# A change to a kernel

A Trainium2 kernel in Tile. Each change is traced through the code before it is run; then its result is given, and at the end why.

## The inputs

From the reference program:

~~~python
D_MODEL = 1024
BATCH = 1
SEQ = 1024
DEPTH = 2
N_MIXERS = 2
N_ATTN_LAYERS = (DEPTH + 1) // 2
N_HGRN_LAYERS = DEPTH // 2
ATTN_HEAD_DIM = 64
ATTN_HEADS = D_MODEL // ATTN_HEAD_DIM
DILATED_PATTERNS = ((128, 1), (512, 4), (2048, 16))
N_GROUPS = len(DILATED_PATTERNS)
ROPE_THETA = 10000.0
HGRN_EXPAND = 128
HGRN_HEADS = D_MODEL // HGRN_EXPAND
HGRN_DK = HGRN_EXPAND
HGRN_DV = D_MODEL // HGRN_HEADS
HGRN_CHUNK = 64
D_FF = 4 * D_MODEL
LN_EPS = 1e-5
RMS_EPS = 1e-6
DEEPNORM_ALPHA = (2 * DEPTH) ** 0.25
DEEPNORM_BETA = (8 * DEPTH) ** -0.25
kernel_name = 'hybrid_dilated_attn_hgrn2_deepnorm'
F32 = jnp.float32
_drawn_inputs = setup_inputs
def setup_inputs(seed: int = 0) -> dict:
    key = jax.random.key(seed)
    ks = jax.random.split(key, 13)
    d_attn_in = N_GROUPS * 3 * ATTN_HEADS * ATTN_HEAD_DIM
    d_attn_out = ATTN_HEADS * ATTN_HEAD_DIM
    d_hgrn_in = 2 * HGRN_HEADS * HGRN_DK + HGRN_HEADS * HGRN_DV
    d_hgrn_out = HGRN_HEADS * HGRN_DV
    nrm = lambda k, shape, scale: jax.random.normal(k, shape, F32) * scale
    return {
        'x': nrm(ks[0], (BATCH, SEQ, D_MODEL), 1.0),
        'attn_w_in': nrm(ks[1], (N_ATTN_LAYERS, D_MODEL, d_attn_in), D_MODEL ** -0.5),
        'attn_w_out': nrm(ks[2], (N_ATTN_LAYERS, d_attn_out, D_MODEL), d_attn_out ** -0.5 * DEEPNORM_BETA),
        'hgrn_w_in': nrm(ks[3], (N_HGRN_LAYERS, D_MODEL, d_hgrn_in), D_MODEL ** -0.5),
        'hgrn_w_out': nrm(ks[4], (N_HGRN_LAYERS, d_hgrn_out, D_MODEL), d_hgrn_out ** -0.5 * DEEPNORM_BETA),
        'hgrn_norm_g': 1.0 + nrm(ks[5], (N_HGRN_LAYERS, d_hgrn_out), 0.02),
        'lb_logits': nrm(ks[6], (DEPTH, HGRN_HEADS * HGRN_DK), 0.1),
        'ln_mix_g': 1.0 + nrm(ks[7], (DEPTH, D_MODEL), 0.02),
        'ln_mix_b': nrm(ks[8], (DEPTH, D_MODEL), 0.02),
        'ln_ffn_g': 1.0 + nrm(ks[9], (DEPTH, D_MODEL), 0.02),
        'ln_ffn_b': nrm(ks[10], (DEPTH, D_MODEL), 0.02),
        'ffn_w_up': nrm(ks[11], (DEPTH, D_MODEL, D_FF), D_MODEL ** -0.5),
        'ffn_w_down': nrm(ks[12], (DEPTH, D_FF, D_MODEL), D_FF ** -0.5 * DEEPNORM_BETA),
    }
def setup_inputs(seed=0):
    import zlib
    import numpy as np
    out = dict(_drawn_inputs(seed))
    spreads = {}
    factors = {'hgrn_norm_g': 60.239, 'lb_logits': 8.0}
    for name, (base, spread) in spreads.items():
        noise = np.random.default_rng([zlib.crc32(name.encode()), seed]).standard_normal(out[name].shape)
        drawn = base * np.exp(spread * noise) if base else spread * noise
        out[name] = __import__('jax').numpy.asarray(drawn.astype(out[name].dtype))
    for name, factor in factors.items():
        out[name] = (out[name] * factor).astype(out[name].dtype)
    return out
~~~

## The kernel

This version passes the check below. Parts that the changes do not touch are left out, as marked.

~~~python
import math
from contextlib import ExitStack
import concourse.bass as bass
import concourse.tile as tile
from concourse import mybir
from concourse.masks import make_identity
from concourse._compat import with_exitstack
F32 = mybir.dt.float32
F32R = mybir.dt.float32r
U8 = mybir.dt.uint8
AF = mybir.ActivationFunctionType
ALU = mybir.AluOpType
AX = mybir.AxisListType
P = 128
D = 1024
S = 1024
NK = D // P
# ... lines 18 to 20 left out
GORD = (2, 1, 0)
NG = 3
FF = 4096
NFF = FF // P
ALPHA = 4 ** 0.25
LN_EPS = 1e-5
# ... lines 27 to 35 stand in the diff
NAHEAD = 8
NSTAY = 4
LATE = 2
LOADUP = 6
SPLITUP = 3
HOLD = 5
# ... lines 42 to 45 left out
LOADW = 8
SPLITW = 5
UNIT0 = 3
KEEP = {9: 2, 11: 3, 13: 4, 15: 5, 18: 6}
RESIDENT = 2
MIX = ((20, 21, 21, 24, 25, 30, 31, 32, 33, 33, 34, 35, 35, 36),
# ... lines 52 to 58 stand in the diff
    ctx: ExitStack,
    tc: tile.TileContext,
    x: bass.AP,
    xT: bass.AP,
    w_attn: bass.AP,
    w_attn_out: bass.AP,
# ... lines 65 to 76 left out
    masks: bass.AP,
    cmask: bass.AP,
    smask: bass.AP,
    bsel: bass.AP,
    out: bass.AP,
):
# ... lines 83 to 89 stand in the diff
    def U(name, dt=F32):
        return up.tile([P, 1024], dt, name=name, tag="u")
    def bank(tag, name):
        return ps.tile([P, 512], F32, name=name, tag=tag, bufs={"mm": 3, "s": 2, "pt": 2, "o": 1}[tag])
    def small(shape, name, bufs=4, dt=F32):
        return sp.tile(shape, dt, name=name, tag=name, bufs=bufs)
    act = nc.scalar.activation
    class in_order:
        def __init__(self, engines):
            self.engines = engines
        def __enter__(self):
            self.first = len(nc.cur_bb.bb.instructions)
        def __exit__(self, *_):
            before = {}
            for i in list(nc.cur_bb.bb.instructions)[self.first:]:
                if i.engine in self.engines:
                    if i.engine in before:
                        tc.add_manual_dep(i, before[i.engine], mybir.DependencyInfo(
                            mybir.DependencyClass.NoSync, mybir.DependencyReason.DATA), reason="in_order")
                    before[i.engine] = i.name
# ... lines 110 to 118 left out
    def split(raw, hi, lo):
        act(hi, raw, AF.Copy)
        nc.vector.tensor_sub(lo, raw, hi.bitcast(F32))
    def w_load(ap, name):
        raw = U(name + "r")
        nc.sync.dma_start(raw, ap)
        hi = U(name + "h", F32R)
        lo = U(name + "l", F32R)
        split(raw, hi, lo)
        return hi, lo
    class XT:
        def __init__(self, name):
            self.hi = [U(name + "h", F32R) for _ in range(NK // 2)]
            self.lo = [U(name + "l", F32R) for _ in range(NK // 2)]
        def h(self, k, c=slice(0, 512)):
            return self.hi[k // 2][:, (k % 2) * 512 + c.start:(k % 2) * 512 + c.stop]
        def l(self, k, c=slice(0, 512)):
            return self.lo[k // 2][:, (k % 2) * 512 + c.start:(k % 2) * 512 + c.stop]
    def new_xT(half, name):
        return XT(name)
    def proj(w, xs):
        wh = w[0].rearrange("p (k c) -> p k c", c=P)
        wl = w[1].rearrange("p (k c) -> p k c", c=P)
        o = bank("mm", "pmm")
        for k in range(NK):
            nc.tensor.matmul(o, wh[:, k], xs.h(k), start=k == 0, stop=False)
            nc.tensor.matmul(o, wh[:, k], xs.l(k), start=False, stop=False)
            nc.tensor.matmul(o, wl[:, k], xs.h(k), start=False, stop=k == NK - 1)
        return o
    def rows(ps_t, a, w, t, dm, ks, start, stop):
        n = len(ks)
        for i, k in enumerate(ks):
            ah, al = a[k]
            wh, wl = w[k][:2]
            c = slice(dm * 512, dm * 512 + 512)
# ... lines 154 to 160 left out
    def ln_math(z, gB, bB, store=None):
        st = small([P, 2, 6], "lnst")
        for i in range(2):
            nc.vector.bn_stats(st[:, i], z[:, i * 512:(i + 1) * 512])
        mv = small([P, 2], "lnmv")
        nc.vector.bn_aggr(mv, st)
# ... lines 167 to 174 left out
        if store is not None:
            for i in range(2):
                c = slice(i * 512, i * 512 + 512)
# ... lines 178 to 182 left out
    def z_tr(z):
        out_ = []
        for j in range(2):
            pt = bank("pt", "lnpt")
# ... lines 187 to 189 left out
            out_.append(pt)
        return out_
    def put(his, los, src, c, eng=None):
        src = src.rearrange("p (k c) -> p k c", c=P)
        for i in range(2):
            hi = his[i].rearrange("p (k c) -> p k c", c=512)[:, :, c]
            lo = los[i].rearrange("p (k c) -> p k c", c=512)[:, :, c]
            act(hi, src[:, 2 * i:2 * i + 2], AF.Copy)
            (eng or nc.vector).tensor_sub(lo, src[:, 2 * i:2 * i + 2], hi.bitcast(F32))
    def ln_tr(t, z, xs):
        x_ = xs[t // 4]
        c = slice((t % 4) * P, (t % 4) * P + P)
        for j, pt in enumerate(z_tr(z)):
            put(x_.hi[2 * j:2 * j + 2], x_.lo[2 * j:2 * j + 2], pt, c)
    class Fast:
# ... lines 205 to 215 left out
        def keep(self, n, t):
# ... lines 217 to 219 left out
        def add(self, t, z):
            half, c = t // 4, slice((t % 4) * P, (t % 4) * P + P)
            first = not self.seen or self.seen[0] == half
            self.seen.append(half)
            v, g = nc.vector, nc.gpsimd
            p0, p1 = z_tr(z)
            def scratch(n):
                return wp.tile([P, 512], F32, name=f"fs{n}", tag="p" if n % 2 else "pts")
# ... lines 228 to 234 left out
            if first:
                a, b = ("11", "21") if half == 0 else ("12", "22")
                act(self.keep(a, t), p0, AF.Copy)
                act(self.keep(b, t), p1, AF.Copy)
                return
            t1, t2, t3, t4 = (scratch(n) for n in (1, 2, 3, 4))
            if half == 1:
# ... lines 242 to 244 left out
                g.tensor_sub(t1, w12, self.keep("11", t))
# ... lines 246 to 248 left out
                g.tensor_sub(t4, self.keep("21", t), t2)
            else:
                b22 = self.keep("22", t)
                v.tensor_sub(t1, self.keep("12", t), p0)
                g.tensor_sub(t3, b22, self.keep("12", t))
# ... lines 254 to 259 left out
    def parts_of(src, name):
        t = U(name, F32R)
        split(src, t[:, 0:512], t[:, 512:1024])
        return t
    def attention(pre, hc):
# ... lines 265 to 267 left out
        groups = [units[i:i + 2] for i in range(0, len(units), 2)]
# ... lines 269 to 271 left out
        pairs = [[(block(u, 1), block(u, 0)) for u in us] + [(block(us[0], 2), block(us[1], 2))] for us in groups]
        ORDA = (2, 1, 6, 7, 4, 5, 3)
        seq = [(gi, i, j) for gi in range(len(groups)) for i in ORDA for j in range(3)]
        L, R = slice(0, 512), slice(512, 1024)
        xtd = dp.tile([7, 2, P, 2048], F32, name="xtd")
        opT, xr, xc = {}, {}, {}
        def load_x(b, q, cs=(slice(0, 1024),)):
            half, k0 = int(b[1]) - 1, (int(b[0]) - 1) * 2048 + q * 1024
            xr.setdefault(b, []).append(U("x" + b))
# ... lines 281 to 286 left out
        def make_T(i):
# ... lines 288 to 296 left out
            src = xc.pop(src) if src == "T3" or src == "T4" else xc[src] if src in xc else xr[src]
            hi = [U("xh", F32R) for _ in range(2)]
            lo = [U("xl", F32R) for _ in range(2)]
            for q in range(2):
                if i == 2:
                    for c in (L, R):
                        split(src[q][:, c], hi[q][:, c], lo[q][:, c])
                else:
                    split(src[q], hi[q], lo[q])
            return hi, lo
        def keep_T(m):
            for n, part in enumerate(opT[m]):
                for q in range(2):
                    nc.sync.dma_start(xtd[ORDA[m] - 1, n][:, q * 1024:(q + 1) * 1024], part[q].bitcast(F32))
        def get_T(m, n):
            if m >= 7 * len(groups):
# ... lines 313 to 326 left out
        raw, H = {}, {}
        def load_w(n):
            if n >= len(seq):
                return
            gi, i, j = seq[n]
            for half in {1: (0,), 2: (0,), 6: (0, 1), 7: (0, 1), 3: (0, 1), 5: (1,), 4: (1,)}[i]:
                if (gi, j, half) not in raw:
                    raw[gi, j, half] = U("w" + "ab"[half])
                    nc.sync.dma_start(raw[gi, j, half], w_attn[pairs[gi][j][half]])
# ... lines 336 to 340 left out
        def split_w_(n):
            if n >= len(seq):
                return
            gi, i, j = seq[n]
            v = nc.vector
            a = [raw[gi, j, half][:, c] if (gi, j, half) in raw else None for half in (0, 1) for c in (L, R)]
            if i == 6:
                t = U("wc")
                s1, s2 = comb[gi, j] = t[:, L], t[:, R]
# ... lines 350 to 353 left out
            elif i == 4:
                s2 = comb[gi, j][1]
                v.tensor_sub(s2, raw[gi, j, 0][:, R], s2)
            src = a[{2: 1, 1: 0, 7: 2, 4: 3}[i]] if i in (2, 1, 7, 4) else comb[gi, j][0 if i == 5 else 1]
# ... lines 358 to 361 left out
        def low_w(n):
            if n in lows:
                v = nc.vector
                v.tensor_sub(H[n][:, R], lows.pop(n), H[n][:, L].bitcast(F32))
# ... lines 366 to 373 left out
        def constants2():
            selw = wp.tile([P, 512], F32, name="selw", tag="p")[:, :NG * P]
# ... lines 376 to 384 left out
        def rope(e, g, nm):
            rot = U("rot")
            for b4 in range(4):
                o = (b4 ^ 1) * 32
                nc.sync.dma_start(rot[b4 * 32:b4 * 32 + 32, :], e[o:o + 32, :])
            qT = U(nm)
# ... lines 391 to 397 stand in the diff
            def vtrans():
                vn = U("vn")
                for j in range(2):
                    pt = bank("pt", "vpt")
                    for i in range(4):
                        b = j * 4 + i
                        nc.tensor.transpose(pt[:, i * P:(i + 1) * P], vT[:, b * P:(b + 1) * P], ident)
                    act(vn[:, j * 512:(j + 1) * 512], pt, AF.Copy)
                st["vn"] = vn
            def qk(b0):
                sb = [bank("s", "s").rearrange("p (b k) -> p b k", b=2) for _ in range(2)]
                for j in range(2):
                    b = b0 + j
                    prev = has_prev(b)
                    n = 256 if prev else 128
                    k0 = (b - 1 if prev else b) * P
                    for h in range(2):
                        nc.tensor.matmul(sb[h][:, j, :n], qT[h * HD:(h + 1) * HD, b * P:(b + 1) * P],
                                         kT[h * HD:(h + 1) * HD, k0:k0 + n], start=True, stop=True,
                                         skip_group_check=True)
                for j in range(2):
                    b = b0 + j
                    prev = has_prev(b)
                    n = 256 if prev else 128
                    m = mask[:, 0:256] if prev else (mask[:, 256:384] if g == 2 else mask[:, 128:256])
                    p = wp.tile([P, 2, 256], F32, name="p", tag="p")
                    for h in range(2):
                        nm = sS[:, 0, h, b:b + 1]
                        nc.vector.tensor_tensor_reduce(p[:, h, :n], sb[h][:, j, :n], m, -0.125, 3.0e38,
                                                       op0=ALU.add, op1=ALU.min, accum_out=nm)
                    for h in range(2):
                        act(p[:, h, :n], p[:, h, :n], AF.Exp, bias=sS[:, 0, h, b:b + 1], scale=-1.0,
                            accum_out=sS[:, 1, h, b:b + 1])
                    st["p", b] = p
            def ptr(b):
                p = st.pop(("p", b))
                nb = 2 if has_prev(b) else 1
                pt = bank("pt", "ppt")
                for h in range(2):
                    for i in range(nb):
                        nc.tensor.transpose(pt[:, (h * nb + i) * P:(h * nb + i + 1) * P],
                                            p[:, h, i * P:(i + 1) * P], ident)
                pts = wp.tile([P, 512], F32, name="pts", tag="pts")
                act(pts[:, :2 * nb * P], pt[:, :2 * nb * P], AF.Copy)
# ... lines 442 to 448 stand in the diff
                for i in range(nb):
                    kb = b - nb + 1 + i
                    for h in range(2):
                        nc.tensor.matmul(o[h * HD:(h + 1) * HD, (b % 4) * P:(b % 4 + 1) * P],
                                         st["vn"][:, kb * P + h * HD:kb * P + (h + 1) * HD],
                                         pts[:, (h * nb + i) * P:(h * nb + i + 1) * P],
                                         start=i == 0, stop=i == nb - 1, skip_group_check=True)
                if b % 4 == 3:
                    hb = b // 4
                    d = DIL[g]
                    if d == 1:
                        act(og[:, hb * 512:(hb + 1) * 512], o, AF.Copy)
                    else:
# ... lines 462 to 467 stand in the diff
                [lambda: pv(0), lambda: pv(1), lambda: qk(4), lambda: ptr(2), lambda: ptr(3)],
                [lambda: pv(2), lambda: pv(3), lambda: qk(6), lambda: ptr(4), lambda: ptr(5)],
                [lambda: pv(4), lambda: pv(5), lambda: ptr(6), lambda: ptr(7)],
                [lambda: pv(6), lambda: pv(7)],
            ]
        def combine_tr(pr, g, sS, ml):
            pt = bank("pt", "mpt")
            nc.tensor.transpose(pt[:32, 0:P], sS.rearrange("p w a b -> p (w a b)"), ident)
            sr = small([32, P], "sr", 2)
            act(sr, pt[:32, 0:P], AF.Copy)
            yield
            md = mdram[pr, g]
            nc.sync.dma_start(md.rearrange("w h (b q) -> (w h b) q", q=P), sr)
            yield
# ... lines 482 to 490 left out
            yield
        def combine(pr, ml):
# ... lines 493 to 504 left out
            yield
# ... lines 506 to 509 left out
            yield
# ... lines 511 to 513 left out
            fh = wp.tile([P, 512], F32R, name="fh", tag="p")[:16, :NG * P].rearrange("p (g t) -> p g t", t=P)
            fl = wp.tile([P, 512], F32R, name="fl", tag="pts")[:16, :NG * P].rearrange("p (g t) -> p g t", t=P)
            act(fh, l, AF.Copy)
            yield
            v.tensor_sub(fl, l, fh.bitcast(F32))
            yield
            for g in range(NG):
                for i, f in enumerate((fh, fl)):
# ... lines 522 to 524 left out
            yield
        def combine_mul(pr, og, hb):
            c = slice(hb * 512, hb * 512 + 512)
            acc = og[0]
            for g in GORD:
                fb = bank("pt", "fb")
                nc.tensor.matmul(fb, sel[:, g * P:(g + 1) * P], frow[:, c], start=True, stop=True)
                nc.vector.tensor_mul(og[g][:, c], og[g][:, c], fb)
                yield
            nc.vector.tensor_add(og[2][:, c], og[2][:, c], og[1][:, c])
            nc.vector.tensor_add(acc[:, c], acc[:, c], og[2][:, c])
            yield
            if hb:
                if pr < SPILL[0]:
                    nc.sync.dma_start(ond[0, pr], acc)
                    oN.append(ond[0, pr])
                else:
                    oN.append(acc)
            yield
        oN = []
        fill = {}
        def at(slot, f):
            fill.setdefault(slot, []).append(f)
        ep, acc, part = {}, {}, {}
        ml, ogs = {}, {}
# ... lines 550 to 554 left out
        def product(n):
            gi, i, j = seq[n]
            begin, end = i in (2, 1, 5), i in (2, 4, 3)
            if begin:
                acc[j] = bank("mm", "pmm")
            o, w = acc[j], H.pop(n)
            hi, lo = opT[n // 3]
            for k in range(4):
                wh, wl = w[:, k * P:(k + 1) * P], w[:, 512 + k * P:512 + (k + 1) * P]
                c = slice(k % 2 * 512, k % 2 * 512 + 512)
                nc.tensor.matmul(o, wh, hi[k // 2][:, c], start=begin and k == 0, stop=False, skip_group_check=True)
                nc.tensor.matmul(o, wh, lo[k // 2][:, c], start=False, stop=False, skip_group_check=True)
                nc.tensor.matmul(o, wl, hi[k // 2][:, c], start=False, stop=end and k == 3, skip_group_check=True)
            v = nc.vector
            if i == 2:
                ep[gi, j, 0] = U("vT" if j == 2 else "e")
                if j == 2:
                    part[0] = U("vp")
            if i == 6:
                ep[gi, j, 1] = U("vT" if j == 2 else "e")
            dx, dy = (DIL[u[1]] for u in groups[gi]) if j == 2 else (1, 1)
            ex, ey = ep[gi, j, 0], ep.get((gi, j, 1))
# ... lines 577 to 600 left out
        res = {}
        tail = []
        def unit_work(gi, a, base):
            pr, g = groups[gi][a]
            if pr not in ml:
                ml[pr] = small([16, 2, NG, P], "ml", 1)
                ogs[pr] = [None] * NG
            sS = small([P, 2, 2, 8], "stats", 3)
            adds = {}
            def rope_of(t):
# ... lines 611 to 617 stand in the diff
            work = []
            later = [lambda: [f() for f in work.pop(0)] for _ in range(5)]
            trs = combine_tr(pr, g, sS, ml[pr])
            stats = [lambda: next(trs, None)] * 3
            mix = []
            if g == GORD[-1]:
                steps = combine(pr, ml[pr])
                mix = [lambda: next(steps, None)] * 5
                for hb in range(2):
                    muls = combine_mul(pr, ogs[pr], hb)
                    mix += [lambda muls=muls: next(muls, None)] * (4 + hb)
# ... lines 629 to 634 stand in the diff
        for c in (R, L):
            for j in range(3):
                if (c, j) != (R, 0):
                    first_w(j, c)
            if c == R:
# ... lines 640 to 645 left out
        for n in range(LOADW):
            load_w(n)
        for n in range(SPLITW):
            split_w_(n)
            if n <= SPLITW - 2:
# ... lines 651 to 656 stand in the diff
            if j == 1 and n // 3 >= 5:
                get_T(n // 3 + 2, 0)
            if j == 2 and n // 3 >= 5:
                get_T(n // 3 + 2, 1)
            if n == 11:
                constants()
            if n == 30:
# ... lines 664 to 672 stand in the diff
            if n in KEEP:
                keep_T(KEEP[n])
            product(n)
            for f in fill.pop(n, []):
                f()
            low_w(n + SPLITW - 2)
            split_w_(n + SPLITW)
            if n % 21 == 14:
                last = gi == len(groups) - 1
                base = n + 7
                work = [unit_work(gi, a, base) for a in range(2)]
                for a in range(2):
                    adds, rope_of, core, stats, mix = work[a]
                    steps = [f for t in range(2) for f in (lambda rope_of=rope_of, t=t: rope_of(t),
                                                           lambda adds=adds, t=t: adds[t][0](),
                                                           lambda adds=adds, t=t: adds[t][1]())]
                    if last:
                        both = [lambda f=f: (f[0](), f[1]()) for f in (steps[1:3], steps[4:6])]
                        tail.append(([steps[0], both[0], steps[3], both[1]], core, stats, mix))
                        continue
                    for k, f in zip(ROPES[a], steps):
                        at(base + k, f)
                    for k, f in enumerate(core):
# ... lines 696 to 717 stand in the diff
            self.w, self.raw, self.xo = {}, {}, [None, None]
        def load_w(self, k):
            raw = U("wor")
# ... lines 721 to 741 stand in the diff
            nc.sync.dma_start(raw[:, c], self.w_dram[k][:, c])
            split(raw[:, c], hi[:, c], lo[:, c])
            if dm == 1:
                self.w[k] = (hi, lo)
        def load(self, k, oN, h):
            if k >= SPILL[self.mixer]:
                self.raw[k] = oN[k]
                return
            self.raw[k] = U("onr")
            c = slice(h * 512, h * 512 + 512)
            nc.sync.dma_start(self.raw[k][:, c], oN[k][:, c])
        def split_k(self, k, h):
            if self.xo[h] is None:
                self.xo[h] = new_xT(h, self.name + "o")
            split(self.raw[k][:, h * 512:(h + 1) * 512], self.xo[h].h(k), self.xo[h].l(k))
        def pre(self, oN):
            for k in range(NPRE):
                self.load(k, oN, 0)
# ... lines 760 to 766 stand in the diff
        name = pr.name
        split_k = pr.split_k
        for k in range(NK):
# ... lines 770 to 781 stand in the diff
                zt = U("z")
                nc.sync.dma_start(zt, resid(len(z)))
                z.append(zt)
        load_z(2)
        parts = {}
        total = max(len(fill), 1)
# ... lines 788 to 793 stand in the diff
                    f()
                count[1] += 1
        def stage_a(tiles, ks):
            os = [bank("mm", "pmm") for _ in tiles]
            for k in ks:
                for (t, dm), o in zip(tiles, os):
                    rows(o, a, w, t, dm, (k,), k == ks[0], k == ks[-1])
                    tick()
            for (t, dm), o in zip(tiles, os):
                c = slice(dm * 512, dm * 512 + 512)
                nc.vector.scalar_tensor_tensor(z[t][:, c], z[t][:, c], ALPHA, o, op0=ALU.mult, op1=ALU.add)
                parts[t, dm] = ks
        ahead = [k for k in range(NK)]
        def second(n):
            for _ in range(n):
                if ahead and len(oN) > ahead[0]:
# ... lines 810 to 818 stand in the diff
                pr.load_w(k)
                pr.split_w(k, 1)
            k = len(ks)
            if k < 7 and len(oN) > k and k < len(w):
                pr.raw[k] = oN[k]
                split_k(k, 0)
                ks = ks + [k]
            stage_a([(t, dm)], ks)
            if n >= EARLY[pr.mixer]:
                second(2)
        while len(w) < NK:
            k = len(w)
            pr.load_w(k)
            pr.split_w(k, 1)
# ... lines 833 to 844 stand in the diff
        def fin(t, dms=(0, 1)):
            load_z(t)
            for dm in dms:
                o = bank("mm", "pmm")
                c = slice(dm * 512, dm * 512 + 512)
                old = parts.get((t, dm), [])
                rows(o, a, w, t, dm, [k for k in range(NK) if k not in old], True, True)
                if old:
                    nc.vector.tensor_add(z[t][:, c], o, z[t][:, c])
                else:
                    nc.vector.scalar_tensor_tensor(z[t][:, c], z[t][:, c], ALPHA, o, op0=ALU.mult, op1=ALU.add)
            if 1 in dms:
# ... lines 857 to 870 stand in the diff
        tr(3)
        fin(6, (1,))
        fin(7)
        late = []
        for t in (4, 5, 6, 7):
            late += [None] * LATE + [lambda t=t: tr(t)]
        return xn, late
    def ffn(li, xf, late, res, gB_ap, bB_ap, last, pre=None):
# ... lines 879 to 881 left out
        NP = NFF // 2
        v, g = nc.vector, nc.gpsimd
        L, R = slice(0, 512), slice(512, 1024)
        seq = [(p, i) for p in range(NAHEAD) for i in (1, 2)]
        seq += [(p, i) for p in range(NAHEAD) for i in (6, 5, 7, 4, 3)]
        seq += [(p, i) for p in range(NAHEAD, NP) for i in (1, 6, 2, 7, 5, 4, 3)]
        raw, comb, H = {}, {}, {}
        st = [{} for _ in range(NP)]
        def key(p, half, i):
            return p, half, p < NAHEAD and i < 3
        def load_up(n):
            if n >= len(seq):
                return
            p, i = seq[n]
            if i == 6 and NSTAY <= p < NAHEAD:
                t = st[p]["a"] = U("upa")
# ... lines 898 to 904 left out
        def split_up(n):
            if n >= len(seq):
                return
            p, i = seq[n]
# ... lines 909 to 915 left out
            if i in (6, 7):
                c1 = wp.tile([P, 512], F32, name="wc1", tag="p")
                c2 = wp.tile([P, 512], F32, name="wc2", tag="pts")
# ... lines 919 to 927 left out
        def high_up(p, i, src):
            t = H[p, i] = U("H", F32R)
            act(t[:, L], src, AF.Copy)
            lows.append((t, src))
        lows = []
        def low_up():
            while lows:
                t, src = lows.pop(0)
                v.tensor_sub(t[:, R], src, t[:, L].bitcast(F32))
        def pair_tile(p, name):
            if name not in st[p]:
                st[p][name] = U("up" + name)
            return st[p][name][:, L], st[p][name][:, R]
        def acc(p, i):
            n = "A" if i < 3 else "B" if i in (6, 7) else "D" if i == 4 else "C"
            if n not in st[p]:
                even = ("mm", "mm", "mm")
                odd = ("s", "s", "o")
                tags = odd if p % 2 else even
                st[p][n] = bank("mm" if p < NAHEAD and n == "A" else tags["ABCD".index(n) % 3], "pup")
            return st[p][n]
# ... lines 949 to 955 left out
        def product_up(n):
            p, i = seq[n]
            o, w, b = acc(p, i), H.pop((p, i)), NB[i - 1]
            begin, end = i in (1, 6, 5, 4), i in (2, 7, 4, 3)
            for k in range(4):
                wh, wl = w[:, k * P:(k + 1) * P], w[:, 512 + k * P:512 + (k + 1) * P]
                nc.tensor.matmul(o, wh, xf.h(b, k), start=begin and k == 0, stop=False, skip_group_check=True)
                nc.tensor.matmul(o, wh, xf.l(b, k), start=False, stop=False, skip_group_check=True)
                nc.tensor.matmul(o, wl, xf.h(b, k), start=False, stop=end and k == 3, skip_group_check=True)
# ... lines 965 to 977 left out
            elif i == 7:
                u3, c22 = pair_tile(p, "c")
                v.tensor_add(u3, o, p1)
                if p < NAHEAD:
                    v.tensor_add(c22, st[p]["C"], u3)
# ... lines 983 to 999 left out
        def sum_up(n):
            for f, o_, a_, b_, p, name in [sums.pop(0) for _ in range(min(n, len(sums)))]:
                f(o_, a_, b_)
                store(p, name, o_)
        ORD = (1, 6, 7, 5, 4, 2)
        PASS = ((0, 1), (2,), (3,))
        steps = [(i, j, (0, 1, 2, 3)) for i in ORD for j in range(NP)]
        steps += [(3, j, qs) for qs in PASS for j in range(NP)]
# ... lines 1008 to 1012 left out
        def load_down(n):
            if n >= len(steps):
                return
            i, j, qs = steps[n]
# ... lines 1017 to 1112 left out
        def mix(t, c, other):
# ... lines 1114 to 1117 left out
        def tr(t):
            if xn[t // 4] is None:
                xn[t // 4] = new_xT(t // 4, f"f{li}n")
            ln_tr(t, z[t], xn)
# ... lines 1122 to 1200 left out
        order = in_order((mybir.EngineType.PE, mybir.EngineType.DVE, mybir.EngineType.SP, ))
# ... lines 1202 to 1219 left out
        order = in_order(())
# ... lines 1221 to 1231 left out
    def hgrn_consts():
# ... lines 1233 to 1239 left out
        mx = c8("mx")
# ... lines 1241 to 1297 left out
    def hgrn(xs, late, consts, pre, gw):
# ... lines 1299 to 1304 left out
        order, loaded, prefetch = gw.order, gw.loaded, gw.prefetch
        def head_pieces(hd, kd, kd2, qd, vT, dec, oNt):
            st = {}
            def trans(src, name):
                d = U(name)
                for j in range(2):
                    pt = bank("pt", "hpt")
# ... lines 1312 to 1315 left out
                st[name] = d
            def amat(j):
                s = bank("s", "as")
# ... lines 1319 to 1323 left out
            def kv(j):
                if j == 0:
                    st["S"] = [U("stA"), U("stB")]
                kb = [bank("s" if j else "pt", "kvps") for _ in range(2)]
                cs = [c for c in range(j * 8, j * 8 + 8) if c < NCH - 1]
                for c in cs:
                    r = slice((c % 2) * CH, (c % 2) * CH + CH)
                    t = c // 2
                    nc.tensor.matmul(kb[c % 2][:, (t % 4) * P:(t % 4 + 1) * P], st["k2n"][r, t * P:(t + 1) * P],
                                     st["vn"][r, t * P:(t + 1) * P], start=True, stop=True, skip_group_check=True)
# ... lines 1334 to 1341 left out
            def state(c):
                return st["S"][c // 8][:, (c % 8) * P:(c % 8 + 1) * P]
            def omat(j):
                o = bank("o" if j == 0 else "s", "ho")
                for i in range(4):
                    t = j * 4 + i
                    cs = slice(i * P, (i + 1) * P)
                    nc.tensor.matmul(o[:, cs], aTs[j][:, cs], st["vn"][:, t * P:(t + 1) * P],
# ... lines 1350 to 1355 left out
                sq = wp.tile([P, 512], F32, name="sq", tag="p")
# ... lines 1357 to 1366 left out
                on = wp.tile([P, 512], F32, name="on", tag="pts")
                nc.vector.tensor_mul(on.rearrange("p (t e) -> p t e", e=P), o.rearrange("p (t e) -> p t e", e=P),
                                     w[:, 3].unsqueeze(2).broadcast_to([P, 4, P]))
                st["on", j] = on
            def otr(j):
                on = st.pop(("on", j))
                pt = bank("pt", "opt")
                for i in range(4):
                    nc.tensor.transpose(pt[:, i * P:(i + 1) * P], on[:, i * P:(i + 1) * P], ident)
# ... lines 1376 to 1378 left out
            return [
                [lambda: trans(vT, "vn"), lambda: amat(0), lambda: amat(1), lambda: trans(kd2, "k2n")],
# ... lines 1381 to 1386 left out
        oN = []
# ... lines 1388 to 1390 left out
        for hd in range(8):
# ... lines 1392 to 1399 left out
            for t, h in slots:
# ... lines 1401 to 1405 left out
                if bi == len(order) - 1 and h == 1 and hd:
                    pre(oN)
# ... lines 1408 to 1411 left out
                if pend:
                    for f in pend.pop(0):
                        f()
                if late:
                    late.pop(0)()
# ... lines 1417 to 1454 left out
            oNt = U("oN")
            oN.append(ond[1, hd] if hd < SPILL[1] else oNt)
            new = head_pieces(hd, cur["kd"], cur["kd2"], cur["qd"], e[2], cur["dec"], oNt)
            pend = [(pend[i] if i < len(pend) else []) + new[i] for i in range(len(new))]
        return oN, pend
    ond = dp.tile([2, NK, P, S], F32, name="ond")
    hds = [dp.tile([7, NFF // 2, P, 512], F32, name=f"hd{i}") for i in range(2)]
    p1d = dp.tile([2, NAHEAD, P, 512], F32, name="p1d")
    x1d = dp.tile([S, D], F32, name="x1d")
    x3d = dp.tile([S, D], F32, name="x3d")
# ... lines 1465 to 1479 stand in the diff
    import numpy as np
    f = np.float32
    half = HD // 2
    inv = (f(10000.0) ** (-np.arange(half, dtype=f) * f(2.0 / HD))).astype(f)
    ang = inv[:, None] * np.arange(S, dtype=f)[None, :]
# ... lines 1485 to 1502 left out
def _arrays(inputs):
    import numpy as np
    i = {k: np.asarray(v) for k, v in inputs.items()}
    def cols(w):
        n = w.shape[-1] // P
        return w.reshape(NK, P, n, P).transpose(2, 1, 0, 3).reshape(n, P, NK * P)
    x = i["x"][0]
    xt = x.T.reshape(NK, P, 2, 512).transpose(2, 1, 0, 3).reshape(2, P, NK * 512)
    arr = {
# ... lines 1512 to 1514 left out
        "w_attn_out": i["attn_w_out"][0].reshape(NK, P, D),
        "w_hgrn": cols(i["hgrn_w_in"][0]),
        "w_hgrn_out": i["hgrn_w_out"][0].reshape(NK, P, D),
# ... lines 1518 to 1543 left out
~~~

## The check

Each version is built for the chip and then run in the instruction-level simulator with its race detector on. The run must end, and the outputs must be finite and agree with the reference within bounds. A version can fail by a data race, a semaphore race, a deadlock, NaN or inf, wrong values, a read of memory that it has not written, or a refusal by the build. The simulator fills memory that was never written with NaN and refuses most reads of bytes that still belong to an earlier tile. Tile gives a tile its slot at its first write; tiles of one tag take their slots in the order in which the code first writes them, while other ready work may be reordered; a deadlock over slots is found when the kernel is built.

## Change 1, to the kernel above

~~~diff
--- before.py
+++ after.py
@@ -27,9 +27,10 @@
 RMS_EPS = 1e-6
 CH = 64
 NCH = S // CH
-NSLOT = 50
+NSLOT = 49
 NPRE = 2
-PREA = 3
+PREA = 6
+PINSP = 228
 SPILL = (6, 5)
 NKA = (6, 7)
 EARLY = (2, 0)
@@ -52,7 +53,12 @@
        (30, 31, 33, 34, 35, 37, 38, 39, 41, 41, 42, 42, 42, 43))
 STATS = ((12, 13, 15), (21, 22, 24))
 ROPES = ((-5, -3, -3, -1, 1, 2), (5, 7, 7, 9, 11, 11))
-ROPES0 = ((-5, -2, -1, 2), (-4, 0, 1, 4))
+MIX0 = (20, 21, 21, 22, 23, 25, 26, 27, 27, 28, 29, 30, 30, 31)
+ROPES0 = ((-5, -2, -2, 0), (-4, -1, -1, 0))
+TCORE = ((3, 9, 15, 21, 27, 33), (6, 12, 18, 24, 30, 36))
+TROPE = (1, 5)
+TSTATS = ((25, 26, 30), (28, 29, 33))
+TMIX = (38, 40, 41, 43, 44, 48, 49, 50, 51, 52, 53, 54, 55, 55)
 OFFS = ((1, 3, 5, 7, 9, 11), (10, 12, 14, 16, 18, 20))
 @with_exitstack
 def trunk_kernel(
@@ -83,7 +89,7 @@
     nc = tc.nc
     cp = ctx.enter_context(tc.tile_pool(name="cp", bufs=1))
     up = ctx.enter_context(tc.tile_pool(name="up", bufs=NSLOT))
-    wp = ctx.enter_context(tc.tile_pool(name="wp", bufs=3))
+    wp = ctx.enter_context(tc.tile_pool(name="wp", bufs=4))
     sp = ctx.enter_context(tc.tile_pool(name="sp", bufs=4))
     ps = ctx.enter_context(tc.tile_pool(name="ps", bufs=1, space=bass.MemoryType.PSUM))
     dp = ctx.enter_context(tc.tile_pool(name="dp", bufs=1, space=bass.MemoryType.DRAM))
@@ -391,7 +397,7 @@
             nc.vector.tensor_mul(cls(qT, g), nat(e, g), nat(cosT, g))
             return qT, (lambda: nc.vector.tensor_mul(rot, rot, sinT),
                         lambda: nc.vector.tensor_add(cls(qT, g), cls(qT, g), nat(rot, g)))
-        def pieces(pr, g, qT, kT, vT, og, sS):
+        def pieces(pr, g, qT, kT, vT, og, sS, last):
             st = {}
             def has_prev(b):
                 return (g == 0 and b > 0) or (g == 1 and b % 2 == 1)
@@ -442,7 +448,7 @@
                 st["pt", b] = pts
             def pv(b):
                 if b % 4 == 0:
-                    st["o"] = bank("o", "o")
+                    st["o"] = bank("mm" if last == 2 else "o", "o")
                 o = st["o"]
                 pts = st.pop(("pt", b))
                 nb = 2 if has_prev(b) else 1
@@ -462,6 +468,15 @@
                         r = d // 2
                         act(og.rearrange("p (n r) -> p r n", r=d)[:, hb * r:(hb + 1) * r, :],
                             o.rearrange("p (r n) -> p r n", r=r), AF.Copy)
+            if last:
+                return [
+                    [lambda: qk(0), vtrans],
+                    [lambda: ptr(0), lambda: ptr(1), lambda: qk(2)],
+                    [lambda: pv(0), lambda: pv(1), lambda: ptr(2), lambda: ptr(3), lambda: qk(4)],
+                    [lambda: pv(2), lambda: pv(3), lambda: ptr(4), lambda: ptr(5), lambda: qk(6)],
+                    [lambda: pv(4), lambda: pv(5), lambda: ptr(6), lambda: ptr(7)],
+                    [lambda: pv(6), lambda: pv(7)],
+                ]
             return [
                 [lambda: qk(0), vtrans],
                 [lambda: qk(2), lambda: ptr(0), lambda: ptr(1)],
@@ -611,7 +626,8 @@
                 res[a, t], adds[t] = rope(ep.pop((gi, a, 0 if t == 1 else 1)), g, "qT" if t == 0 else "kT")
             def begin():
                 ogs[pr][g] = U("og")
-                p = pieces(pr, g, res.pop((a, 0)), res.pop((a, 1)), ep.pop((gi, 2, a)), ogs[pr][g], sS)
+                p = pieces(pr, g, res.pop((a, 0)), res.pop((a, 1)), ep.pop((gi, 2, a)), ogs[pr][g], sS,
+                           a + 1 if gi == len(groups) - 1 else 0)
                 for f in p[0]:
                     f()
                 work.extend(p[1:])
@@ -629,6 +645,7 @@
             return adds, rope_of, [begin] + later, stats, mix
         order = in_order((mybir.EngineType.PE, mybir.EngineType.DVE))
         order.__enter__()
+        queue = in_order((mybir.EngineType.SP,))
         load_x("21", 0, (L, R))
         first_w(0, R)
         load_x("21", 1, (L, R))
@@ -651,6 +668,8 @@
                 low_w(n)
         for n in range(len(seq)):
             gi, i, j = seq[n]
+            if n == PINSP:
+                queue.__enter__()
             load_w(n + LOADW)
             if j == 0 and n // 3 < 6:
                 get_T(n // 3 + 1, 1)
@@ -664,9 +683,9 @@
                 constants2()
             if n == 36:
                 hc.append(hgrn_consts())
-            if n == len(seq) - 2 * PREA - 3:
+            if n == len(seq) - 3 * PREA - 4:
                 early = pre(oN)
-            if n >= len(seq) - 2 * PREA - 1:
+            if n >= len(seq) - 3 * PREA - 4:
                 next(early, None)
             if n == 0:
                 get_T(2, 0)
@@ -696,22 +715,27 @@
                         at(base + UNIT0 + OFFS[a][k], f)
                     for k, f in zip(STATS[a], stats):
                         at(base + k, f)
-                    for k, f in zip(MIX[a], mix):
+                    for k, f in zip(MIX0 if gi == len(groups) - 2 else MIX[a], mix):
                         at(base + k, f)
                 if last:
                     for a in range(2):
                         for k, f in list(zip(ROPES0[a], tail[a][0])):
-                            if k < -1:
+                            if k < 0:
                                 at(base + k, f)
                                 tail[a][0].remove(f)
-        order.__exit__()
         (ra, ca, sa, _), (rb, cb, sb_, mx) = tail
-        done = [f for n in sorted(fill) for f in fill[n]]
-        mine = [[ra[0]], [rb[0], rb[1]], [ra[1]], [ca[0], rb[2]], [ca[1]], [cb[0]], [ca[2]], [cb[1]], [ca[3]], [cb[2]],
-                [ca[4]] + sa, [cb[3]], [ca[5]], [cb[4]] + sb_, [cb[5]], mx[:1], mx[1:3], mx[3:5], [],
-                mx[5:7], mx[7:10], mx[10:]]
-        lists = [done[k:k + 1] + (mine[k] if k < len(mine) else []) for k in range(max(len(done), len(mine)))]
-        return oN, lists
+        events = {}
+        def on(ts, fs):
+            for t, f in zip(ts, fs):
+                events.setdefault(t, []).append(f)
+        for n in sorted(fill):
+            on([3 * (n - len(seq))] * len(fill[n]), fill[n])
+        on(TROPE, (ra[0], rb[0]))
+        for a, (core, stats) in enumerate(((ca, sa), (cb, sb_))):
+            on(TCORE[a], core)
+            on(TSTATS[a], stats)
+        on(TMIX, mx)
+        return oN, events, (order, queue)
     class Out:
         def __init__(self, w_dram, name, mixer):
             self.w_dram, self.name, self.mixer = w_dram, name, mixer
@@ -721,21 +745,29 @@
             self.w[k] = (U("woh", F32R), U("wol", F32R), raw)
             self.split_w(k, 0)
         def pre_steps(self, oN):
-            for k in range(PREA):
-                self.load(k, oN, 0)
-                raw = U("wor")
-                self.w[k] = (None, None, raw)
-                nc.sync.dma_start(raw[:, :512], self.w_dram[k][:, :512])
-            def steps():
-                for k in range(PREA):
-                    raw = self.w[k][2]
-                    hi, lo = U("woh", F32R), U("wol", F32R)
-                    self.w[k] = hi, lo, raw
-                    split(raw[:, :512], hi[:, :512], lo[:, :512])
-                    yield
-                    self.split_k(k, 0)
-                    yield
-            return steps()
+            for n in range(3 * PREA + 4):
+                k, step = divmod(n, 3)
+                if step == 0 and k < PREA:
+                    self.load(k, oN, 0)
+                    self.load_raw(k)
+                if n >= 4:
+                    k, step = divmod(n - 4, 3)
+                    if step == 1:
+                        self.split_k(k, 0)
+                    else:
+                        self.split_raw(k, step // 2)
+                yield
+        def load_raw(self, k):
+            self.w[k] = (U("wor"),)
+            nc.sync.dma_start(self.w[k][0], self.w_dram[k])
+        def split_raw(self, k, dm):
+            if dm == 0:
+                self.w[k] = (U("woh", F32R), U("wol", F32R)) + self.w[k]
+            hi, lo, raw = self.w[k]
+            c = slice(dm * 512, dm * 512 + 512)
+            split(raw[:, c], hi[:, c], lo[:, c])
+            if dm == 1:
+                self.w[k] = (hi, lo)
         def split_w(self, k, dm):
             hi, lo, raw = self.w[k]
             c = slice(dm * 512, dm * 512 + 512)
@@ -760,7 +792,7 @@
                 self.load_w(k)
             for k in range(NPRE):
                 self.split_k(k, 0)
-    def outproj_ln(pr, oN, fill, resid, gB_ap, bB_ap, keep):
+    def outproj_ln(pr, oN, fill, orders, resid, gB_ap, bB_ap, keep):
         a = {}
         w = pr.w
         xo = pr.xo
@@ -770,12 +802,13 @@
             a[k] = (lambda t, k=k: xo[t // 4].h(k, slice((t % 4) * P, (t % 4) * P + P)),
                     lambda t, k=k: xo[t // 4].l(k, slice((t % 4) * P, (t % 4) * P + P)))
         nka = NKA[pr.mixer]
-        for k in range((PREA, NPRE)[pr.mixer], nka):
-            pr.load(k, oN, 0)
-            pr.load_w(k)
-            split_k(k, 0)
-        for k in range(nka):
-            pr.split_w(k, 1)
+        if not orders:
+            for k in range(NPRE, nka):
+                pr.load(k, oN, 0)
+                pr.load_w(k)
+                split_k(k, 0)
+            for k in range(nka):
+                pr.split_w(k, 1)
         z = []
         def load_z(t):
             while len(z) <= min(t, 7):
@@ -788,6 +821,11 @@
         count = [0, 0]
         ticks = 3 * nka + 5 * 7
         def tick():
+            if orders:
+                for f in fill.pop(count[0], []):
+                    f()
+                count[0] += 1
+                return
             count[0] += 1
             while fill and count[1] * ticks < count[0] * total:
                 for f in fill.pop(0):
@@ -810,9 +848,31 @@
                     k = ahead.pop(0)
                     pr.load(k, oN, 1)
                     split_k(k, 1)
+        def tail():
+            def on(t, f):
+                fill.setdefault(t, []).append(f)
+            for n, k in enumerate((6, 7)):
+                on(4 + 6 * n, lambda k=k: pr.load_raw(k))
+                for dm in range(2):
+                    on(26 + 12 * n + 2 * dm, lambda k=k, dm=dm: pr.split_raw(k, dm))
+            for k in range(6):
+                on(4 * k, lambda k=k: pr.load(k, oN, 1))
+                on(19 + 3 * k, lambda k=k: split_k(k, 1))
+            for n, k in enumerate((6, 7)):
+                on(32 + 24 * n, lambda k=k: (pr.load(k, oN, 0), split_k(k, 0)))
+                on(34 + 23 * n, lambda k=k: split_k(k, 1))
+            for t, dm in [(0, 0), (1, 0), (2, 0), (0, 1), (1, 1), (2, 1), (3, 0), (3, 1), (4, 0), (4, 1)]:
+                load_z(max(t, 1) + 1)
+                stage_a([(t, dm)], list(range(6 if t < 3 else 7)))
+            assert not fill, sorted(fill)
+            for o in orders:
+                o.__exit__()
+        if orders:
+            tail()
         ks = list(range(nka))
-        stage_a([(0, 0), (1, 0), (2, 0)], ks)
-        for n, (t, dm) in enumerate([(0, 1), (1, 1), (2, 1), (3, 0), (3, 1)]):
+        if not orders:
+            stage_a([(0, 0), (1, 0), (2, 0)], ks)
+        for n, (t, dm) in enumerate([] if orders else [(0, 1), (1, 1), (2, 1), (3, 0), (3, 1)]):
             load_z(max(t, 1) + 1)
             if n in (1, 3) and len(w) < NK:
                 k = len(w)
@@ -833,12 +893,13 @@
         while fill:
             for f in fill.pop(0):
                 f()
-        for k in range(len(ks), NK):
+        for k in range(len(ks), NK if not orders else 0):
             pr.raw[k] = oN[k]
             split_k(k, 0)
         gB = bcast_rows(gB_ap, "gB")
         bB = bcast_rows(bB_ap, "bB")
-        second(NK)
+        if not orders:
+            second(NK)
         xn = Fast(name + "f")
         def tr(t):
             xn.add(t, z[t])
@@ -857,14 +918,23 @@
                 ln_math(z[t], gB, bB)
                 nc.sync.dma_start(keep[t * P:(t + 1) * P, :], z[t])
         fin(0)
-        fin(4, (0,))
-        fin(1)
-        fin(4, (1,))
-        fin(2)
-        fin(5, (0,))
-        fin(3)
-        tr(0)
-        fin(5, (1,))
+        if orders:
+            fin(1)
+            fin(5, (0,))
+            fin(2)
+            fin(5, (1,))
+            fin(3)
+            tr(0)
+            fin(4)
+        else:
+            fin(4, (0,))
+            fin(1)
+            fin(4, (1,))
+            fin(2)
+            fin(5, (0,))
+            fin(3)
+            tr(0)
+            fin(5, (1,))
         tr(1)
         tr(2)
         fin(6, (0,))
@@ -1465,15 +1535,15 @@
     x5d = dp.tile([S, D], F32, name="x5d")
     pr = Out(w_attn_out, "a", 0)
     hc = []
-    oN, fill = attention(pr.pre_steps, hc)
-    xf, late = outproj_ln(pr, oN, fill, lambda t: x[t * P:(t + 1) * P, :],
+    oN, fill, orders = attention(pr.pre_steps, hc)
+    xf, late = outproj_ln(pr, oN, fill, orders, lambda t: x[t * P:(t + 1) * P, :],
                           ln_mix_g[0], ln_mix_b[0], x1d)
     hc = hc[0]
     gw = GateW()
     xs, late = ffn(0, xf, late, x1d, ln_ffn_g[0], ln_ffn_b[0], False, lambda: gw.prefetch(0))
     pr = Out(w_hgrn_out, "h", 1)
     oN, fill = hgrn(xs, late, hc, pr.pre, gw)
-    xf, late = outproj_ln(pr, oN, fill, lambda t: x3d[t * P:(t + 1) * P, :],
+    xf, late = outproj_ln(pr, oN, fill, None, lambda t: x3d[t * P:(t + 1) * P, :],
                           ln_mix_g[1], ln_mix_b[1], x5d)
     ffn(1, xf, late, x5d, ln_ffn_g[1], ln_ffn_b[1], True)
 def _constants():
~~~

### Trace

1. The diff in order.
 - Constants: `NSLOT` goes 50 to 49 and `PREA` 3 to 6. `PINSP`, `MIX0`, `TCORE`, `TROPE`, `TSTATS` and `TMIX` are new; `ROPES0` is altered.
 - `wp` bufs go 3 to 4.
 - `pieces` gains `last`; `pv` takes its bank from tag "mm" when `last == 2`, and the piece order differs when `last` is set.
 - The attention loop opens an SP `queue` and starts `pre` earlier. It returns `events` keyed by tick, with both pins still open.
 - `pre_steps` becomes a generator, beside `load_raw` and `split_raw`.
 - `outproj_ln` gains `orders` and `tail()`, and its `fin` order changes.
 - The callers pass `orders` or `None`.

2. Space. One "u" slot of 1024 fp32 is 4096 bytes per partition. The visible `wp` tags "p" and "pts" hold 512 fp32, 2048 bytes each, so one more buffer of both adds 4096. For these tags the two changes cancel.

3. Does the generator line up with its calls? `len(seq)` is 12 × 21 = 252, taking 8 pairs × 3 groups in twos. It is made at n = 252 − 22 = 230 and advanced at 230..251, 22 times, against `range(22)`. Call 0 loads k=0; call 4 is `split_raw(0, 0)`, call 5 `split_k(0, 0)`, call 6 `split_raw(0, 1)`. Call 15 loads k=5 at n=245, and call 21 gives divmod(17,3) = (5,2), the second half of w[5]. `load_raw` fetches all 1024 columns, so both halves were written. All six weights end as `(hi, lo)`.

4. Is `oN[k]` there when loaded? If units run pair by pair in `GORD`, pair 5 ends in group 8, unit 1: base 189, `MIX[1][-1]` = 43, append at n=232; its load is at 245. Pair 4 is appended at 168+36 = 204. k < SPILL[0] = 6, so these come through `ond`, whose write precedes the read in code and which Tile tracks.

5. Last group ropes, base 252. Unit 0: `rope_of(0)` at 247, then `both[0]` and `rope_of(1)` at 250. `rope_of(1)` pops `ep[11, 0, 0]`, whose i=3 product is n=249. Unit 1 pops at 251, its product being n=250. The remaining element of each list is `both[1]`, placed at ticks 1 and 5, ahead of `begin` at 3 and 6. The closing additions in `product` are left out; the printed order has the products first.

6. Do all events get a tick? Tiles with t<3 take 6 ticks each, six of them: 0..35. Four more take 7 each: 36..63. The largest keys are 57 (`34 + 23`), 56 and 55; group 10's leftovers reach 3 × (262 − 252) = 30. Every key is below 64, so `assert not fill` holds. `TMIX` and `mx` both have 14 entries (5 + 4 + 5).

7. Producers before consumers in `tail()`.
 - `oN[6]` is appended at tick 30 and read at 32; `oN[7]` at 55 and read at 56.
 - w[6] is loaded at 4 and split at 26 and 28; tile (3,0), the first with k=6, begins near tick 36.
 - Half 1 of k=0..5 is loaded at 0..20 and split at 19..34; k=6 follows at 34. Tile (4,0) starts near tick 50.
 - w[7] is split at 38 and 40, xo for k=7 at 56 and 57; only `fin` uses it.
 - `fin` takes the complement of `parts`: 6 and 7 for t<3, 7 for t=3 and 4, everything for t≥5.
 No read precedes its write.

8. Combine data. Pair 6's combine calls fall at n=251, 252, 252, 253, 254, hence through tick 6; `ml` has one buffer, and pair 7's third stats step is n=255, tick 9. Pair 6's `frow` is used until tick 30, and pair 7's combine ends at 44. Pair 7's stats end at 30 and 33, before 38. The last `og` copies are at 33 and 36, before the multiplies from 48.

9. Can PSUM "mm", three banks, deadlock when `pv` borrows one? Unit 1 opens it at tick 18 and copies it out at 24; the second is open 30..36. Meanwhile one stage tile accumulates and the next begins: tile 3, `o`, tile 4 is three, with tile 2 already consumed by an earlier DVE instruction. A bank's releaser always stands earlier in code, so pinned PE and DVE do not cross. Tag "o" serves group 10's unit until tick 6 and unit 0 from 15. Groups open at once cover disjoint quadrants as before; the Trainium skill on PSUM says groups open at once must not clear one another's bits within a bank and quadrant, and no second tile shares this bank.

10. Tag "p" with 4 buffers: unit 0 holds two from tick 3, unit 1 two from 6, and `ptr` precedes the next `qk` in the new order. `fh` is live ticks 0..6, with its last read placed before unit 1's `begin` at 6. "pts": two per unit, `pv` ahead of the next `ptr`. Four is enough.

11. "u" slots: does 49 suffice? Slots are given at first write, so `XT` tiles count by pairs. Tick 20: weights 12, xo 6+2, `onr` 5, raw weights 2, z 3, q/k/v of two units 6, og 4, `frow` 1: 41. Tick 27: 40. Tick 40: weights 16, xo 16, z 5, og 4, `frow` 1: 42. Tick 56: 40. The tail fits. Near n=245 `pre` holds about 16 beside three operand sets, H tiles, `ep` and two units; raw loads ahead have run out by then. That total cannot be formed, since `get_T`, the weight lifetimes and parts of `product` are left out. It stays open.

12. Pins: SP is chained in code order from n=228, PE and DVE through the tail. Chains and data edges both point backward in code, so they close no cycle except through slots, step 11. Both exits are called once.

13. The hgrn path with `orders` `None` keeps its lists: `NPRE` replaces an equal index, and `tick` pops the list as before. In the new `fin` order each z is finished before its `tr`.

14. Everything that can be counted closes. The riskiest new access is `load(7, oN, 0)` at tick 56, closed by the append at 55. The remaining danger is a slot deadlock in ticks before the loop's end, which the printed lines do not show. A pass is the likelier forecast.

Verdict before the run: it passes the check (chance of passing: 71 in 100).

### Result

The version passed the check. It also gave the right result on a Trainium2 chip.

## Why change 1 passed

A near version deadlocked:

~~~text
DeadlockException: Deadlock detected!
Tile o_9886 (needed by I-9887, InstMatmult from kernel.py::458) is waiting for a slot of tag 'o' (without tag= or offset=, a tile's tag is its name) of pool 'ps' (bufs=1); all of that tag's slots are held by o_9831.
If the tiles on a line above must be live at the same time, raise bufs= for their tag or give some of them another tag.
  line 1611, in kernel: with _tile.TileContext(nc) as tc:
~~~

From that version to this one:

~~~diff
--- before.py
+++ after.py
@@ -449,5 +449,5 @@
             def pv(b):
                 if b % 4 == 0:
-                    st["o"] = bank("o", "o")
+                    st["o"] = bank("mm" if last == 2 else "o", "o")
                 o = st["o"]
                 pts = st.pop(("pt", b))
@@ -628,5 +628,5 @@
                 ogs[pr][g] = U("og")
                 p = pieces(pr, g, res.pop((a, 0)), res.pop((a, 1)), ep.pop((gi, 2, a)), ogs[pr][g], sS,
-                           gi == len(groups) - 1)
+                           a + 1 if gi == len(groups) - 1 else 0)
                 for f in p[0]:
                     f()
@@ -862,6 +862,5 @@
                 on(32 + 24 * n, lambda k=k: (pr.load(k, oN, 0), split_k(k, 0)))
                 on(34 + 23 * n, lambda k=k: split_k(k, 1))
-            stage_a([(0, 0), (1, 0), (2, 0)], list(range(6)))
-            for t, dm in [(0, 1), (1, 1), (2, 1), (3, 0), (3, 1), (4, 0), (4, 1)]:
+            for t, dm in [(0, 0), (1, 0), (2, 0), (0, 1), (1, 1), (2, 1), (3, 0), (3, 1), (4, 0), (4, 1)]:
                 load_z(max(t, 1) + 1)
                 stage_a([(t, dm)], list(range(6 if t < 3 else 7)))
~~~

The fragile place is the attention output bank when the last group's two units interleave. In `pieces` with `last` set, pv(0) opens a bank in the third piece, and pv(3)'s copy closes it in the fourth. The fifth and sixth pieces repeat this for pv(4) to pv(7). `TCORE` puts unit 0's at ticks 15 to 21 and 27 to 33, unit 1's at 18 to 24 and 30 to 36, so both banks are open at 18 to 21 and again at 30 to 33.

Tag "o" has one buffer. In the near version both units used it: unit 1's first pv matmul at tick 18 needs unit 0's bank, whose pv(2) and pv(3) come at 21, behind that matmul in the PE order that `in_order` pins. The message fits: an `InstMatmult` needs `o_9886` while `o_9831` holds "o". That these are unit 1's and unit 0's tiles is likely; the message names no unit.

Here `bank("mm" if last == 2 else "o", "o")` and `a + 1` send only unit 1 to "mm", which has three buffers. At tick 18 it holds the current stage tile and this bank, earlier stage tiles having been evacuated. Group 10's unit is done with "o" by tick 6. The third hunk stages the first three tiles one at a time instead of together; they still take 18 ticks, and the hunk does not touch tag "o". The rule, that a tile waits for a slot of its own tag, comes from the message and the checker's description.

The trace in hindsight. The forecast was right. Step 9 decided it: it followed unit 1's bank through 18 to 24 and 30 to 36 and set unit 0 alone on "o" from 15.

Step 11 is false in its counts. "z 3" at tick 20 is 4, since `load_z(max(t, 1) + 1)` for tile (2, 0) loads through index 3, so that total is 42, not 41. "og 4" at tick 40 is 3, since pair 6's last reader is the split at 34, so that total is 41, not 42. The total of 40 at tick 56 does not recount either. Counting `frow`, tick 27 has 42 before its pair 6 additions and 40 after them, and tick 56 has 39 (weights 16, xo 16, z 6, og 1). All of these stay below 49.

Step 8 is false in one tick: pair 6's last `frow` matmul falls at 27, and tick 30 is only the append to `oN`. Its conclusion is unaffected.

The slot total near n=245, which step 11 left open on left-out lines, is settled as to deadlock by the pass. Steps 4 and 8 assumed the unit order, which is left out.

To carry over. When two units are interleaved with an engine's order pinned, list for each single-buffer tag the ticks from first write to last read, and check that no second tile of that tag starts inside.
